# A change to a kernel

A Trainium2 kernel in raw Bass. Each change is traced through the code before it is run; then its result is given, and at the end why.

## The inputs

From the reference program:

~~~python
D_MODEL = 1024
BATCH = 1
SEQ = 256
DEPTH = 1
MEM_LEN = 256
D_CONV = D_MODEL
CONV_KERNEL = 31
D_SHORT = D_MODEL
SHORT_KERNEL = 3
D_POOL = D_MODEL
POOL_WINDOWS = (2, 4, 8, 16)
N_POOL_GROUPS = 4
POOL_GROUP = D_POOL // N_POOL_GROUPS
N_BRANCHES = 3
D_IN_PROJ = 2 * D_CONV + 3 * D_SHORT + D_POOL + N_BRANCHES * D_MODEL
N_XHEADS = 4
XHEAD_DIM = D_MODEL // N_XHEADS
N_EXPERTS = 32
TOP_K = 4
D_EXPERT = D_MODEL
SWIGLU_LIMIT = 7.0
SWIGLU_ALPHA = 1.702
EXPERT_BLOCK = 128
DEEPNORM_ALPHA = float((2 * DEPTH) ** 0.25)
DEEPNORM_BETA = float((8 * DEPTH) ** -0.25)
LN_EPS = 1e-5
DEPTH_2 = 2
HEAD_DIM = 64
N_SB_HEADS = 8
N_MOBA_HEADS = 8
N_ATT_HEADS = N_SB_HEADS + N_MOBA_HEADS
ATT_W = N_ATT_HEADS * HEAD_DIM
SB_QBLOCK = 128
MOBA_BLOCK = 256
MOBA_TOPK = 3
MOBA_QBLOCK = 32
N_RET_HEADS = 4
RET_DK = D_MODEL // N_RET_HEADS
RET_DV = 2 * RET_DK
RET_QK_W = N_RET_HEADS * RET_DK
RET_V_W = N_RET_HEADS * RET_DV
RET_CHUNK = 128
D_FF = -(-8 * D_MODEL // 768) * 256
def setup_inputs(seed=0):
    out = dict(first_inputs(seed))
    for name, value in second_inputs(seed + 1).items():
        if name != "x":
            out[name + "_2"] = value
    return out
def setup_inputs(seed=0):
    import zlib
    import numpy as np
    out = dict(_drawn_inputs(seed))
    spreads = {}
    factors = {'mem_ln_g': 4.962,
     'mem_ln_b': 2.891,
     'ln_a_b': 4.214,
     'b_a_out': 3.791,
     'b_gu': 8.0,
     'b_down': 8.0,
     'ret_gn_2': 2.883}
    for name, (base, spread) in spreads.items():
        noise = np.random.default_rng([zlib.crc32(name.encode()), seed]).standard_normal(out[name].shape)
        drawn = base * np.exp(spread * noise) if base else spread * noise
        out[name] = __import__('jax').numpy.asarray(drawn.astype(out[name].dtype))
    for name, factor in factors.items():
        out[name] = (out[name] * factor).astype(out[name].dtype)
    return out
~~~

## The kernel

This version passes the check below. Parts that the changes do not touch are left out, as marked.

~~~python
from contextlib import ExitStack
import concourse.bass as bass
import numpy as np
from concourse import mybir
F32 = mybir.dt.float32
F32R = mybir.dt.float32r
I32 = mybir.dt.int32
U32 = mybir.dt.uint32
ALU = mybir.AluOpType
ACT = mybir.ActivationFunctionType
AX_X = mybir.AxisListType.X
P = 128
D = 1024
T = 256
DC = D // P
TT = T // P
# ... lines 17 to 26 left out
NEXP, TOPK = 32, 4
CAP = 64
# ... lines 29 to 55 left out
CONST1 = [("ident", P), ("later", P), ("before", P), ("slot", P), ("band", len(WINDOWS) * BAND), ("router_b", NEXP)]
# ... lines 57 to 75 left out
class Plan:
# ... lines 77 to 87 left out
    def tile(self, parts):
        t = Tile(parts)
        t.n = len(self.tiles)
        t.slot = (t.n + self.shift) % RING
        self.loaded[t.slot] += 16 * len(parts) - (16 if t.n < 2 else 0)
        t.loaded = self.loaded[t.slot]
# ... lines 94 to 97 left out
    def block(self, parts, rows=D, token=False, before_last=None, by_half=False, wide=False):
# ... lines 99 to 108 left out
        for k0 in range(0, rows, D):
            k1 = min(k0 + D, rows)
            cut, at = [], 0
            for w, c0, n in parts:
                cut.append((w[k0:k1, c0:c0 + n], at, (k1 - k0) // P))
                at += n
            if before_last and k1 == rows:
                before_last()
            t = self.tile(cut)
            for j in range(2):
                u = Unit()
                u.n, u.tile, u.j, u.token = len(self.units), t, j, token
                u.kc = (k1 - k0) // P // (2 if token else 1)
# ... lines 122 to 144 left out
def build_program(nc, a, consts1, consts2, decay, params, rows, gates_out, out):
    with ExitStack() as ctx:
# ... lines 147 to 149 left out
        def sem(name):
            if name not in sems:
                sems[name] = ctx.enter_context(nc.semaphore(name))
            return sems[name]
# ... lines 154 to 194 left out
        def k1(name, n=P):
            return c1[:, C1[name]:C1[name] + n]
        ident = k1("ident")
# ... lines 198 to 349 left out
        last_of = {plan.tiles[n].slot: n for n in range(N1)}
# ... lines 351 to 370 left out
        first_held = [UNDER, SPARE, RING + 1, EARLY] + first_slots + [RING, FRONT, SPLIT]
        steady_from = NEXP // 2
        first_tiles = sorted((taken(e, part), e, part) for e in range(steady_from + 1) for part in range(6))
        first_tiles = first_tiles[0:taken(steady_from + 1, 0)]
        places, loads, held_by, extra, step = {}, [0] * len(held_loaded), {}, 0, 0
        for n, e, part in first_tiles:
            while (first_held[step % len(first_held)] >= ERING and extra == EXTRA_USES) or (
                    first_held[step % len(first_held)] in (SPLIT, EARLY) and step >= len(first_held)):
                step += 1
            b = first_held[step % len(first_held)]
            step, extra = step + 1, extra + (ERING <= b < SPLIT)
            loads[b] += 1
            places[e, part] = b, loads[b], held_by.get(b)
            held_by[b] = n
        def is_steady(e, part):
            return places[e, part][0] == steady[part] and taken(e, part) - places[e, part][2] == 6
        rounds_out = min(e for e in range(steady_from) if all(
            is_steady(m, part) for m in range(e + 2, steady_from) for part in range(RING)) and all(
            is_steady(m, part) for m in range(e + 1, steady_from) for part in (RING, RING + 1)))
        behind = [0] * len(held_loaded)
        for part, b in enumerate(steady):
            behind[b] = steady_from - 1 - places[steady_from - 1, part][1]
        def place(e, part):
            if isinstance(e, int):
                b, n = places[e, part][0:2]
                return b, n + behind[b]
            return steady[part], e
        last_slots = first_slots[0:2]
        def at(t):
            return ring[t.slot]
        def ahead(g):
            u = plan.unit_of[g]
            return min([u + HIGHS - 1] + [stop for stop in plan.stops if stop >= u])
        def raw_part(u):
            if u.token:
                return at(u.tile)[:, u.k_in:u.k_in + u.kc, :]
            return at(u.tile)[:, 0:u.kc, u.j * HALF:(u.j + 1) * HALF]
        def low_part(u):
            if u.token:
                return ring_low[u.tile.slot][:, u.k_in:u.k_in + u.kc, :]
            return ring_low[u.tile.slot][:, 0:u.kc, u.j * HALF:(u.j + 1) * HALF]
        def high_part(u):
            high = w_high[(u.n + HIGHS - UNITS1) % HIGHS]
            if u.token:
                return high[:, :, :].rearrange("p c n -> p (c n)").rearrange("p (k n) -> p k n", n=COLS)[:, 0:u.kc, :]
            return high[:, 0:u.kc, :]
        def wait_evac(eng, g):
            eng.wait_ge(evac[g % BANKS], g // BANKS + 1)
        def wait_evac_all(eng, blocks):
            gs = [g for b in blocks for g in b.groups]
            for g in gs[-BANKS:]:
                wait_evac(eng, g)
        def half(b):
            return b.rearrange("p (c t) -> p c t", c=2)
        def row(t):
            return t.rearrange("p (o t) -> p o t", o=1).to_broadcast([P, DC, T])
        def cut(o, n):
            return arena[:, o:o + n]
        h_tok, acc = tokens(8), tokens(2)
        e0 = 3 * DC * T
        xg_s, xgT = cut(e0, 512), cut(e0 + 512, 512).rearrange("p (h c j) -> p h c j", h=2, c=4)
        gu_s = [cut(e0 + 1024 + 512 * i, 512) for i in range(2)]
        gu_t = [cut(e0 + 2048 + 512 * i, 512) for i in range(2)]
        sig = [cut(e0 + 3072 + 256 * i, 256) for i in range(2)]
        actT = cut(e0 + 3584, 512).rearrange("p (c j) -> p c j", c=DC)
        last_actT = cut(e0, 512).rearrange("p (c j) -> p c j", c=DC)
        y_s, GT = cut(e0 + 4096, 512), cut(e0 + 4608, 256)
        r0 = e0 + 5248
        Ssel = [cut(r0 + 64 * i, 64) for i in range(2)]
        Gsel = [cut(r0 + 128 + 128 * i, 128) for i in range(2)]
        rw = pc("conv_a_w", 0, 256).rearrange("p (k e) -> p k e", k=DC)
        gateT = cut(r0 + 512, 256)
        bdown = cv_pad[:, :, :].rearrange("p c t -> p (c t)")[:, RH * T:RH * T + D]
        def beside_cut(o, n):
            return cv_pad[:, :, :].rearrange("p c t -> p (c t)")[:, o:o + n]
        def pair32(k):
            return beside_cut(64 * k, 64).rearrange("p (i e) -> p i e", i=2)
        lg, mask, ex, gates, posr = [pair32(k) for k in range(5)]
        top8 = beside_cut(320, 16).rearrange("p (i e) -> p i e", i=2)
        idxf = beside_cut(336, 16).rearrange("p (i e) -> p i e", i=2)
# ... lines 451 to 456 stand in the diff
        behind_split = a_pad[:, :, :].rearrange("p c t -> p (c t)")[:, 2 * D:2 * D + 5 * NEXP]
        gain_sums, shift_sums, part_sum = (behind_split[:, NEXP * k:NEXP * (k + 1)] for k in range(3))
        rw_sums = behind_split[:, 3 * NEXP:5 * NEXP]
        lg_parts = rstd[:, 0:P], rstd[:, P:2 * P]
        lg_bank, lg_whole = (bank[5], bank[4]), (bank[6], bank[5])
        idx = sb("idx", [P, 2, 8], U32)
        nrounds = sb("nrounds", [P, 2], I32)
        c2 = a_pad[:, :, :].rearrange("p c t -> p (c t)")
        soft_t = [c2[:, NC2:NC2 + 768].rearrange("p (h n) -> p h n", h=2),
                  cv_pad[:, :, :].rearrange("p c t -> p (c t)")[:, RH * T:RH * T + 768].rearrange("p (h n) -> p h n", h=2)]
        inner = [t[:, j, :] for t in soft_t for j in range(2)]
        dec = cv_pad[:, :, :].rearrange("p c t -> p (c t)")[:, 0:RH * T].rearrange("p (h t) -> p h t", h=RH)
        def k2(name, n=P):
            return c2[:, C2[name]:C2[name] + n]
        prob = [cut(scratch + 512 * h, 512) for h in range(XHEADS)]
        pT = [cut(DC * T + 512 * h, 512) for h in range(XHEADS)]
        xmax, xneg, xsum, xrec = (small[:, 8 * k:8 * k + 8] for k in range(4))
        bmax, bneg, bsum = ([small[:, 32 + 8 * j + 4 * k:36 + 8 * j + 4 * k] for k in range(2)] for j in range(3))
        stats = small[:, 0:24].rearrange("p (i b s) -> p i b s", i=TT, b=2)
        moments = small[:, 24:28].rearrange("p (i m) -> p i m", i=TT)
        inv, warm = small[:, 30:32], small[:, 63:64]
        late_sum, late_var, late_neg = (small[:, k:k + 1] for k in (32, 33, 34))
        NSB = 8
        attn2, q2, kk2 = big(1), big(3), big(4)
        v2 = big(5).rearrange("p c t -> p (c t)").rearrange("p (i f) -> p i f", i=TT)
        v2r = cut(5 * DC * T, 2 * DC * T).rearrange("p (i f) -> p i f", i=TT)
        hidden = (split_big(3, FC), split_big(3, FC, FC * T), None)
        ret_split = (split_big(3, 16), split_big(5, 16), None)
        def pairs(o, n):
            return [cut(o + 768 * k, 768).rearrange("p (h n) -> p h n", h=2) for k in range(n)]
        a_z, a_e, soft = pairs(6 * DC * T, 4), pairs(6 * DC * T + 3072, 4), pairs(2 * DC * T, 2)
        rope_t = cut(2 * DC * T + 1536, 512)
        ff_s = [cut(DC * T + 512 * i, 512) for i in range(2)]
        ff_h = [cut(DC * T + 1024 + 512 * i, 512) for i in range(2)]
        wide_cross = [half(cut(2 * DC * T + 512 * i, 512)) for i in range(4)]
        def wide_layer(n):
            return n // FC_WIDE + WIDE_FROM
        def wide_bank(n):
            first = gate_up[wide_layer(n)][0].groups[0] % BANKS // 2
            return (pair[0], front[first], front[1 - first])[n % FC_WIDE % 3]
        def wide_parts(n):
            both = wide_bank(n)[:, :].rearrange("p (c s t) -> p s c t", c=2, s=2)
            return both[:, 0, :, :], both[:, 1, :, :]
        ret_x = cut(DC * T, 2 * DC * T).rearrange("p (i f) -> p i f", i=TT)
        ret_g = cut(7 * DC * T, 2 * DC * T).rearrange("p (c t) -> p c t", c=16)
        rot_t = [cut(DC * T + 1024 * i, 1024).rearrange("p (h t) -> p h t", h=RH) for i in range(2)]
        gn_stats = rstd[:, 0:48].rearrange("p (h i s) -> p h i s", h=RH, i=TT)
        gn_moments = rstd[:, 48:64].rearrange("p (h i m) -> p h i m", h=RH, i=TT)
        gn_inv, gn_shift = (rstd[:, 64 + 8 * k:72 + 8 * k].rearrange("p (h i) -> p h i", h=RH) for k in range(2))
        ada_bank = (bank[7], bank[6], bank[6], bank[6], bank[6])
        beside = spare[:, :, :].rearrange("p j n -> p (j n)")
        ada_sums = beside[:, 0:2 * D].rearrange("p (s n) -> p s n", s=4)
        lent = beside.rearrange("p (k n) -> p k n", k=DC)
        cv_flat = cv_pad[:, :, :].rearrange("p c t -> p (c t)")
        parted = (big(1), big(3))
        early_sums = [cv_flat[:, RH * T:RH * T + COLS], cv_flat[:, RH * T + COLS:RH * T + 2 * COLS], ada_acc,
                      cv_flat[:, 0:COLS], ada_acc]
        def ada_cols(s):
            n = len(ADA_SETS[s])
            return ada_bank[s][:, 0:4 * n].rearrange("p (q i) -> p q i", q=4)
        def mod_cols(s):
            i = ADA_SETS[s]
            return [t[:, 4 * i.start:4 * i.stop].rearrange("p (i q) -> p q i", q=4) for t in (mod[:, :], pc("ada_b_2", 0, 96))]
        rows_1, rows_2, rows_3 = (arena[:, k * DC * T:(k + 1) * DC * T] for k in (6, 4, 8))
        row_end = cut(17408, D)
        gate_row = [beside[:, (2 + n % 2) * D:(3 + n % 2) * D] for n in range(4)]
        gated = [cut(DC * T + 512 * i, 512) for i in range(2)]
        junk, sums = cut(DC * T + 1024, D), small[:, 0:4]
        out_tok = tokens(2)
        class Turn:
            count = 0
            def __init__(self, block, src, g, b, dst, scale=None):
                self.block, self.src, self.g, self.b, self.dst, self.scale = block, src, g, b, dst, scale
                self.n = Turn.count
                Turn.count += 1
        splits, split_pieces = {}, [0]
        def split(name, src, high, low, turned=False, whole=False):
            first, pieces = split_pieces[0], 4 if turned else 1 if whole else 2
            splits[name] = (first, pieces, src, high, low)
            split_pieces[0] += pieces
# ... lines 537 to 581 left out
        inv_diag = [k1("before"), k1("slot")]
# ... lines 583 to 589 left out
        def _(sp):
# ... lines 591 to 594 left out
            for k in range(2):
# ... lines 596 to 598 left out
                sp.dma_start(ring[plan.tiles[0].slot][:, chunks_k, first_col:first_col + HALF],
                             first[rows_k, :].rearrange("(k p) n -> p k n", p=P)).then_inc(sem(f"first_cols{k}"), 16)
            def load_tile(t):
# ... lines 602 to 604 left out
                for w, at_col, kc in t.parts[0 if t.n else 1:]:
                    if t.n == 1 and at_col == 0:
                        sp.dma_start(ring[t.slot][:, 0:kc, at_col:at_col + w.shape[1]],
                                     w.rearrange("(k p) n -> p k n", p=P)).then_inc(sem("second_cols"), 16)
                    elif w is None:
                        sp.dma_start(ring[t.slot][:, :, 0:256],
                                     a["pool_w"][0].rearrange("g (k p) n -> p (g k) n", p=P)).then_inc(loaded[t.slot], 16)
                    else:
                        sp.dma_start(ring[t.slot][:, 0:kc, at_col:at_col + w.shape[1]],
                                     w.rearrange("(k p) n -> p k n", p=P)).then_inc(loaded[t.slot], 16)
# ... lines 615 to 680 left out
            def slot_tile(slot):
                for name, value in plan.tiles[last_of[slot]].freed:
                    sp.wait_ge(sem(name), value)
                first_tile(slot)
# ... lines 685 to 716 left out
            for k, slot in enumerate(last_slots):
                sp.wait_ge(sem("tiles_taken"), taken(rest + 1, k) + 1)
                part = 4 - 2 * k
                sp.dma_start(down_held[slot][:, 0:part, :],
                             down_rows(NEXP - 1, k)[:, 0:part, :]).then_inc(held_loaded[slot], 16)
# ... lines 722 to 728 left out
            def read_gate(n, written):
                sp.wait_ge(sem("gate_out"), 16 * written)
                sp.dma_start(gate_row[n], gates_out[n:n + 1, :].to_broadcast([P, D])).then_inc(sem("gate_row"), 16)
            for t in plan.tiles[N1:]:
                if t.n < N1 + RING:
                    k = first_slots.index(t.slot)
                    sp.wait_ge(sem("tiles_taken"), taken(rest + 1, k) + (7 if t.slot in last_slots else 1))
# ... lines 736 to 768 left out
        def _(pe):
# ... lines 770 to 773 left out
            def arrived(t):
                pe.wait_ge(loaded[t.slot], t.loaded)
# ... lines 776 to 978 left out
            def pool_windows(i):
                for k in (2 * i, 2 * i + 1):
                    band = k1("band", len(WINDOWS) * BAND)[:, k * BAND:(k + 1) * BAND]
# ... lines 982 to 1097 left out
            pe.wait_ge(sem("r_mask"), 1)
            pe.matmul(bank[3][:, 0:NEXP], k1("before"), mask[:, 0, :], start=True, stop=True)
            pe.matmul(bank[3][:, NEXP:2 * NEXP], ones[:, :], mask[:, 0, :], start=True, stop=False)
            pe.matmul(bank[3][:, NEXP:2 * NEXP], k1("before"), mask[:, 1, :], start=False,
                      stop=True).then_inc(sem("r_pos"), 1)
            pe.matmul(bank[2][:, 0:NEXP], ones[:, :], mask[:, 0, :], start=True, stop=False)
            pe.matmul(bank[2][:, 0:NEXP], ones[:, :], mask[:, 1, :], start=False, stop=True).then_inc(sem("r_pos"), 1)
# ... lines 1105 to 1261 left out
            def sb_after(p):
# ... lines 1263 to 1267 left out
                for j in range(2):
                    dst, L = heads2[p % 2][:, j, :], a_e[p][:, j, :]
                    pe.matmul(dst[:, 0:T], k1("later"), L[:, 0:T], start=True, stop=False)
                    pe.matmul(dst[:, P:T], ones[:, :], L[:, T:T + P], start=False, stop=True)
                    mm = pe.matmul(dst[:, T:T + P], k1("later"), L[:, T:T + P], start=True, stop=True)
# ... lines 1273 to 1443 left out
        def _(act):
            steps = [0]
            def link(ins):
                steps[0] += 1
                ins.then_inc(sem("act_step"), 1)
                act.wait_ge(sem("act_step"), steps[0])
            highs = [0]
            def high_until(n):
                while highs[0] <= n:
# ... lines 1453 to 1455 left out
                    else:
                        act.wait_ge(loaded[u.tile.slot], u.tile.loaded)
# ... lines 1458 to 1720 left out
            act.wait_ge(sem("r_mask"), 1)
            for i in range(TT):
                ins = nc.scalar.activation(ex[:, i, :], lg[:, i, :], ACT.Exp, bias=negm[:, i:i + 1])
# ... lines 1724 to 1975 left out
        def _(dve):
            steps = [0]
            def link(ins):
                steps[0] += 1
                ins.then_inc(sem("dve_step"), 1)
                dve.wait_ge(sem("dve_step"), steps[0])
# ... lines 1982 to 1995 left out
            def bcast(b, n):
                return b.rearrange("p (o t) -> p o t", o=1).to_broadcast([P, n, T])
# ... lines 1998 to 2109 left out
            def early_sum(n):
                for _ in range(n):
# ... lines 2112 to 2115 left out
                    if k == 0:
                        if i in LENT:
                            dve.wait_ge(sem("lent_in"), 16 * (LENT.index(i) + 1))
                        else:
                            dve.wait_ge(loaded[ada[i].slot], ada[i].loaded)
# ... lines 2121 to 2212 left out
            V.tensor_reduce(rows4[:, :], ident.rearrange("p (g i) -> p i g", g=4)[:, 0:ADA_WIDTH, :], AX_X, ALU.add).then_inc(sem("consts_set"), 1)
# ... lines 2214 to 2304 left out
                return V.scalar_tensor_tensor(out=gscale[:, DC * k:DC * (k + 1)],
                                              in0=mod[:, first + DC * j:first + DC * (j + 1)],
                                              scalar=1.0, in1=pc("norm_gains_2", DC * k, DC), op0=ALU.add,
                                              op1=ALU.mult)
            def x_max(h):
                dve.wait_ge(sem("x_scores"), h + 1)
                link(V.tensor_reduce(xmax[:, 2 * h:2 * h + 2], half(bank[h][:, :]), AX_X, ALU.max))
                V.tensor_scalar(xneg[:, 2 * h:2 * h + 2], xmax[:, 2 * h:2 * h + 2], -XD ** -0.5, None,
                                ALU.mult).then_inc(sem("x_max"), 1)
            def x_scale(h):
                dve.wait_ge(sem("x_exp"), h + 1)
                link(V.reciprocal(xrec[:, 2 * h:2 * h + 2], xsum[:, 2 * h:2 * h + 2]))
                for i in range(TT):
                    ins = V.tensor_scalar(half(prob[h])[:, i, :], half(prob[h])[:, i, :],
                                          xrec[:, 2 * h + i:2 * h + i + 1], None, ALU.mult)
                ins.then_inc(sem("x_prob"), 1)
            low_until(units_of(xq[1])[1])
            early_sum(8)
            def per_expert(name):
                return pc(name, 0, DC).rearrange("p (k o) -> p k o", o=1).to_broadcast([P, DC, NEXP])
            V.tensor_reduce(part_sum, ident.rearrange("p (g i) -> p i g", g=4), AX_X, ALU.add)
            dve.wait_ge(sem("router_in"), 32)
            V.tensor_tensor(rw_shift, rw, per_expert("ln2_b"), ALU.mult)
            link(V.tensor_tensor(rw, rw, per_expert("ln2_g"), ALU.mult))
            V.tensor_reduce(rw_sums[:, 0:NEXP], rw.rearrange("p k e -> p e k"), AX_X, ALU.add)
            V.tensor_reduce(rw_sums[:, NEXP:2 * NEXP], rw_shift.rearrange("p k e -> p e k"), AX_X,
                            ALU.add).then_inc(sem("r_weights"), 1)
            x_max(0)
            x_max(1)
            x_scale(0)
            x_max(2)
            x_scale(1)
            x_max(3)
            x_scale(2)
            x_scale(3)
            low_until(units_of(xo[0])[0])
            split_low("attn", (0,))
            low_until(units_of(xo[0])[1])
            split_low("attn", (1,))
            dve.wait_ge(sem("r_logits"), 1)
            dve.wait_ge(sem("c1_in"), 16)
            V.tensor_scalar(gain_sums, bank[6][:, 0:NEXP], -1.0, None, ALU.mult)
            link(V.tensor_tensor(shift_sums, bank[6][:, NEXP:2 * NEXP], k1("router_b", NEXP), ALU.add))
            dve.wait_ge(sem("rows_in"), 32)
            g2, b2 = rows_2[:, 0:D], rows_2[:, D:2 * D]
            for o, b in enumerate(xo):
                for i, g in enumerate(b.groups):
                    low_until(plan.unit_of[g] if o else min(ahead(g), units_of(*xo)[-1]))
                    dve.wait_ge(sem("mm_done"), plan.done[g])
                    x = x_tok[:, i, 512 * o:512 * (o + 1)]
                    V.tensor_tensor(x, x, bank[g % BANKS][:, :], ALU.add).then_inc(evac[g % BANKS], 1)
                    wait_evac(dve, g)
                    if o and i:
                        turned = turn_2.groups[1]
                        dve.wait_ge(sem("mm_done"), plan.done[turned])
                        V.tensor_copy(x2_first[1], bank[turned % BANKS][:, :]).then_inc(evac[turned % BANKS], 1)
                    measure(i, o, x_tok)
                    if o:
                        spread(i)
                        dve.wait_ge(sem("spread"), spreads[0])
                        V.scalar_tensor_tensor(out=h_tok[:, i, :], in0=x_tok[:, i, :], scalar=moments[:, i, 0:1], in1=g2,
                                               op0=ALU.subtract, op1=ALU.mult).then_inc(sem("centred"), 1)
            for i in range(TT):
                invert(i)
                dve.wait_ge(sem("r_logits"), i + 2)
                link(V.scalar_tensor_tensor(out=lg[:, i, :], in0=gain_sums, scalar=moments[:, i, 0:1],
                                            in1=lg_whole[i][:, 0:NEXP], op0=ALU.mult, op1=ALU.add))
                link(V.scalar_tensor_tensor(out=lg[:, i, :], in0=lg[:, i, :], scalar=inv[:, i:i + 1], in1=shift_sums,
                                            op0=ALU.mult, op1=ALU.add))
            def finish_hidden(i):
                dve.wait_ge(sem("centred"), i + 1)
                V.scalar_tensor_tensor(out=h_tok[:, i, :], in0=h_tok[:, i, :], scalar=inv[:, i:i + 1], in1=b2,
                                       op0=ALU.mult, op1=ALU.add).then_inc(sem("h_tok"), 1)
            slot = k1("slot")
            def select(it):
                for i in range(TT):
                    ins = V.tensor_scalar(Ssel[i], slot[:, 0:CAP], pos_of[:, i, bass.ds(it, 1)], None, ALU.is_equal)
                ins.then_inc(sem("m_sel"), 1)
            for i in range(TT):
                ins = V.max(top8[:, i, :], lg[:, i, :])
# ... lines 2385 to 2403 stand in the diff
                                        scalar=-FAR, in1=mask, op0=ALU.add, op1=ALU.mult))
            def positions(r):
                return V.tensor_scalar(pos_of[:, :, NEXP * r:NEXP * (r + 1)], posr, FAR - r * CAP, None, ALU.add)
            link(positions(0))
            select(0)
            finish_hidden(1)
            dve.wait_ge(sem("r_pos"), 2)
            V.tensor_reduce(cmax[:, 0:1], bank[2][:, 0:NEXP], AX_X, ALU.max)
            dve.wait_ge(sem("r_exp"), 1)
            link(V.tensor_tensor(ex, ex, mask, ALU.mult))
            link(V.tensor_reduce(den[:, 0:2], ex, AX_X, ALU.add))
            link(V.reciprocal(rden[:, 0:2], den[:, 0:2]))
            for i in range(TT):
                ins = V.tensor_scalar(gates[:, i, :], ex[:, i, :], rden[:, i:i + 1], None, ALU.mult)
            ins.then_inc(sem("r_gates"), 1)
            dve.wait_ge(sem("m_gather"), 1)
            select(1)
            dve.wait_ge(sem("r_gates"), 1)
            for r in range(T // CAP):
                V.tensor_copy(gate_of[:, :, NEXP * r:NEXP * (r + 1)], gates)
            for r in range(1, T // CAP):
                positions(r)
            link(V.tensor_scalar(over[:, 0:1], cmax[:, 0:1], float(CAP), 1.0, ALU.is_gt, ALU.add))
            for k in range(2, T // CAP):
                link(V.tensor_scalar(over[:, 1:2], cmax[:, 0:1], float(k * CAP), None, ALU.is_gt))
                link(V.tensor_tensor(over[:, 0:1], over[:, 0:1], over[:, 1:2], ALU.add))
            link(V.tensor_scalar(over[:, 1:2], over[:, 0:1], float(NEXP), -2.0, ALU.mult, ALU.add))
            V.tensor_copy(nrounds[:, :], over[:, 0:2]).then_inc(sem("rounds_ready"), 1)
            dve.wait_ge(sem("ada_reduced"), 1)
            mod_0, bias_0 = mod_cols(0)
            link(V.tensor_tensor(mod_0, ada_cols(0), bias_0, ALU.add))
            scales(0)
            scales(1).then_inc(sem("mod_ready"), 1)
            for q in range(4):
                i, f = q // 2, slice((q % 2) * 512, (q % 2 + 1) * 512)
                V.tensor_scalar(acc[:, i, f], h_tok[:, i, f], ALPHA, None, ALU.mult).then_inc(sem("m_acc"), 1)
            dve.wait_ge(sem("m_acc"), 4)
            dve.wait_ge(sem("rounds_ready"), 1)
            def select_gated(it):
                for i in range(TT):
                    ins = V.tensor_scalar(Gsel[i], slot, pos_of[:, i, bass.ds(it, 1)], gate_of[:, i, bass.ds(it, 1)],
                                          ALU.is_equal, ALU.mult)
                ins.then_inc(sem("m_gsel"), 1)
            def activate(it, b, dst=actT, first=2):
                tv = gu_t[b].rearrange("p (c j) -> p c j", c=8)
                gate = gu_t[b].rearrange("p (c g j) -> p c g j", c=4, g=2)[:, :, 0, :]
                up = gu_t[b].rearrange("p (c g j) -> p c g j", c=4, g=2)[:, :, 1, :]
                e = it % NEXP
                bias = par[:, bass.ds(e * 16 + (PCOL["b_gu"] + 8 * b), 8)].rearrange(
                    "p (c o) -> p c o", o=1).to_broadcast([P, 8, CAP])
                dve.wait_ge(sem("m_guturn"), it * 2 + (b + 1))
                V.tensor_tensor(tv, bank[first + b][:, :].rearrange("p (c j) -> p c j", c=8), bias,
                                ALU.add).then_inc(sem("m_vec"), 1)
                dve.wait_ge(sem("m_vec"), it * 6 + (3 * b + 1))
                V.tensor_scalar(gate, gate, LIMIT, None, ALU.min).then_inc(sem("m_gate"), 1)
                V.tensor_scalar(up, up, LIMIT, -LIMIT, ALU.min, ALU.max).then_inc(sem("m_vec"), 1)
                dve.wait_ge(sem("m_vec"), it * 6 + (3 * b + 2))
                dve.wait_ge(sem("m_gate"), it * 2 + (b + 1))
                V.scalar_tensor_tensor(out=up, in0=up, scalar=1.0, in1=gate, op0=ALU.add,
                                       op1=ALU.mult).then_inc(sem("m_vec"), 1)
                dve.wait_ge(sem("m_vec"), it * 6 + (3 * b + 3))
                dve.wait_ge(sem("m_sig"), it * 2 + (b + 1))
                V.tensor_tensor(dst[:, 4 * b:4 * b + 4, :], up, sig[b].rearrange("p (c j) -> p c j", c=4),
                                ALU.mult).then_inc(sem("m_act"), 1)
            def accumulate(e):
                for q in range(4):
                    dve.wait_ge(sem("m_scatter"), e * 4 + (q + 1))
                    i, f = q // 2, slice((q % 2) * 512, (q % 2 + 1) * 512)
                    V.tensor_tensor(acc[:, i, f], acc[:, i, f], bank[4 + q][:, :], ALU.add).then_inc(sem("m_acc"), 1)
                dve.wait_ge(sem("m_acc"), e * 4 + 8)
            activate(0, 0)
            activate(0, 1)
            rest = dve.value_load(nrounds[0:1, 1:2], min_val=NEXP - 2, max_val=T // CAP * NEXP - 2)
            with dve.Fori(0, rest) as e:
                dve.wait_ge(sem("m_gather"), e + 2)
                select(e + 2)
                select_gated(e)
                activate(e + 1, 0)
                activate(e + 1, 1)
                accumulate(e)
# ... lines 2484 to 2522 left out
            def masks(name):
                return k2(name).rearrange("p (h k j) -> p h k j", h=1, k=1).to_broadcast([P, 2, 2, P])
# ... lines 2525 to 2530 left out
            def ada_sum(n):
                for _ in range(n):
# ... lines 2533 to 2536 left out
                    if k == 0:
                        dve.wait_ge(loaded[t.slot], t.loaded)
# ... lines 2539 to 2570 left out
            def soft_mask(m):
# ... lines 2572 to 2578 left out
                V.tensor_reduce(bmax[k][:, 0:2], soft[k][:, :, 0:P], AX_X, ALU.max)
                link(V.tensor_reduce(bmax[k][:, 2:4], soft[k][:, :, P:P + T], AX_X, ALU.max))
                V.tensor_scalar(bneg[k], bmax[k], -HD ** -0.5, None, ALU.mult).then_inc(sem("b_max"), 1)
            def soft_scale(m):
# ... lines 2583 to 2585 left out
                for i in range(2):
                    s = soft[k][:, :, P * i:P + 2 * P * i]
                    r = bsum[k][:, 2 * i:2 * i + 2].rearrange("p (h o) -> p h o", o=1).to_broadcast([P, 2, P + P * i])
# ... lines 2589 to 2826 left out
def _constants():
    i = np.arange(P)
    t = np.arange(T)
    one = {
# ... lines 2831 to 2833 left out
        "slot": np.tile(np.arange(CAP), (P, 2)),
# ... lines 2835 to 2881 left out
~~~

## The check

Each version is built for the chip and then run in the instruction-level simulator with its race detector on. The run must end, and the outputs must be finite and agree with the reference within bounds. A version can fail by a data race, a semaphore race, a deadlock, NaN or inf, wrong values, a read of memory that it has not written, or a refusal by the build. The simulator fills memory that was never written with NaN and refuses most reads of bytes that still belong to an earlier tile. The race detector takes semaphore waits and drains, with what follows from them, as order. Queue order serves between TensorE's matmuls and transposes, except in the row-tile case below; on another engine it does not order a compute instruction's write after an earlier compute instruction's read, whatever the distance. It also counts as data races, when nothing orders them, two engines on one PSUM bank and 32-partition quadrant, reads included; two matmuls from different row tiles of one tiling mode into one bank and quadrant; and two Pool instructions in which different Q7 cores both read or both write the same 16 partitions, the cores being counted from each operand's start partition. A wait on an engine's compute instruction covers its earlier compute instructions. Most reads of SBUF or PSUM bytes last written under another tensor's name are refused, padding included.

## Change 1, to the kernel above

~~~diff
--- before.py
+++ after.py
@@ -451,6 +451,7 @@
         negm, den, rden, cmax, over = (beside_cut(352 + 2 * k, 2) for k in range(5))
         MAXIT = T // CAP * NEXP
         pos_of, gate_of = (beside_cut(384 + 256 * k, 2 * MAXIT).rearrange("p (i e) -> p i e", i=2) for k in range(2))
+        is_choice = beside_cut(384, TT * TOPK * NEXP).rearrange("p (i k e) -> p i k e", i=TT, k=TOPK)
         band = c1[:, C1["band"]:C1["band"] + len(WINDOWS) * BAND]
         x2_first, x2_second = (beside_cut(512, 512), beside_cut(0, 512)), (band[:, 512:1024], beside_cut(512, 512))
         rw_shift = band[:, 512:768].rearrange("p (k e) -> p k e", k=DC)
@@ -2385,19 +2386,13 @@
             link(ins)
             for i in range(TT):
                 V.max_index(idx[:, i, :], top8[:, i, :], lg[:, i, :])
-            link(V.tensor_scalar(negm[:, 0:2], top8[:, :, 0:1].rearrange("p i e -> p (i e)"), -1.0, None, ALU.mult))
+            V.tensor_scalar(negm[:, 0:2], top8[:, :, 0:1].rearrange("p i e -> p (i e)"), -1.0, None, ALU.mult)
             link(V.tensor_copy(idxf, idx[:, :, :]))
-            for k in range(TOPK):
-                for i in range(TT):
-                    if k == 0:
-                        ins = V.tensor_scalar(mask[:, i, :], k1("slot", NEXP), idxf[:, i, 0:1], None, ALU.is_equal)
-                    else:
-                        ins = V.scalar_tensor_tensor(out=mask[:, i, :], in0=k1("slot", NEXP),
-                                                     scalar=idxf[:, i, k:k + 1], in1=mask[:, i, :],
-                                                     op0=ALU.is_equal, op1=ALU.add)
-                if k < TOPK - 1:
-                    link(ins)
-            ins.then_inc(sem("r_mask"), 1)
+            chosen = [TT, TOPK, NEXP]
+            link(V.tensor_tensor(
+                is_choice, k1("slot", NEXP).rearrange("p (i k e) -> p i k e", i=1, k=1).to_broadcast([P] + chosen),
+                idxf[:, :, 0:TOPK].rearrange("p i (k e) -> p i k e", e=1).to_broadcast([P] + chosen), ALU.is_equal))
+            V.tensor_reduce(mask, is_choice.rearrange("p i k e -> p i e k"), AX_X, ALU.add).then_inc(sem("r_mask"), 1)
             finish_hidden(0)
             dve.wait_ge(sem("r_pos"), 1)
             link(V.scalar_tensor_tensor(out=posr, in0=bank[3][:, 0:2 * NEXP].rearrange("p (i e) -> p i e", i=2),
~~~

### Trace

1. The diff in order.
- Hunk 1 adds the name `is_choice = beside_cut(384, TT * TOPK * NEXP)`, a [P, 2, 4, 32] view of `cv_pad`. No new space is taken.
- Hunk 2a removes `link(...)` from the `negm` instruction. `link` is the increment of `dve_step` plus the Vector queue's wait for it.
- Hunk 2b keeps `link(V.tensor_copy(idxf, idx[:, :, :]))`.
- Hunk 2c removes eight mask instructions over k = 0..3, i = 0..1, with three `link`s and the `r_mask` increment.
- Hunk 2d adds one linked `V.tensor_tensor` into `is_choice` and one `V.tensor_reduce` into `mask`, which carries the `r_mask` increment.

2. Columns of `is_choice`. TT = T // P = 2, so the length is 2·4·32 = 256 and the columns are 384..639. MAXIT = 256 // 64 · 32 = 128, so `pos_of` is also 384..639 and `gate_of` is 640..895. `is_choice` therefore lies exactly over `pos_of`. `mask` = `pair32(1)` is 64..127, `top8` 320..335, `idxf` 336..351, and `negm` through `cmax` 352..361. No operand of the new instructions overlaps another. All are parts of `cv_pad`, so the tensor name does not change.

3. Does `positions(0)` overwrite `is_choice` while the reduce still reads it? The reduce increments `r_mask`. TensorE runs `pe.wait_ge(sem("r_mask"), 1)`, then matmuls ending in `.then_inc(sem("r_pos"), 1)`. The Vector queue runs `dve.wait_ge(sem("r_pos"), 1)` before `posr` and `link(positions(0))`. The reduce has therefore completed before the first write of `pos_of`. The later `positions(r)` come after that as well. Closed by the `r_pos` wait.

4. Are there earlier users of columns 384..639? `x2_first` is at 512..1023 and 0..511, and `x2_second[1]` at 512..1023. These are written around the router's logits. Before `lg[:, i, :]` is formed, the Vector queue waits for `r_logits` at i + 2, that is 2 and then 3. The TensorE code that increments `r_logits` is left out, so its last read of `x2_second[1]` cannot be quoted. The printed part is consistent: `lg` at 0..63 already overwrites `x2_first[1]` at this stage. No fault is visible here.

5. Values of the new compare. `slot` is `np.tile(np.arange(CAP), (P, 2))`, so its first 32 columns hold 0..31. It is viewed as [P,1,1,32] and broadcast to [P,2,4,32]. `idxf[:, :, 0:TOPK]` is [P,2,4] with steps 8 and 1; it becomes [P,2,4,1] and is broadcast over 32 with step 0. Element (i,k,e) is 1 exactly when e equals choice k of token tile i. For i = 0, k = 0 it writes columns 384..415; for i = 0, k = 3, 480..511; for i = 1, k = 3, 608..639. All are inside the range.

6. Values of the reduce. The input "p i e k" has free steps 128, 1, 32 and counts 2, 32, 4. AX_X sums the innermost k. The output `mask` is [P,2,32], the sum of four equalities, which is what the removed loop accumulated. All is fp32, and sums of 0 and 1 are exact.

7. Legality. Every operand is in SBUF and starts at partition 0, so the two tensor inputs share a quadrant. Each has three free dims, which fits the three 3-D patterns that the Trainium skill's scalar-operand page gives for `tensor_tensor`. For the reduce's three free dims the Trainium skill does not say, but the SBUF page describes an operand as a 4-D layout with the partition count held separately. No refusal follows.

8. The order `idxf` → `is_choice` → `mask`: the copy into `idxf` is linked, so the compare reads finished values. The compare is linked, so the reduce reads finished values. `lg` and `top8` were finished by the linked writes above them. Closed by the two `link`s.

9. `negm` without its link. Its reader is `nc.scalar.activation(ex..., bias=negm[:, i:i + 1])` after `act.wait_ge(sem("r_mask"), 1)`. The wait is met by the reduce, and a wait on an engine's compute instruction covers its earlier compute instructions. `negm` is safe for its own reader.

10. What else did that link cover? The sequence is now:
- `V.max_index(idx[:, 0, :], ...)`, no increment;
- `V.max_index(idx[:, 1, :], ...)`, no increment;
- `V.tensor_scalar(negm...)`, no increment;
- `link(V.tensor_copy(idxf, idx[:, :, :]))`.
The copy reads all of `idx`, whose 16 columns both `max_index` instructions write. Formerly the wait inside `link(negm)` stood before the copy, and it covered both `max_index`. Now the last wait before the copy is the one after `top8`, which precedes the `max_index` instructions. The wait in `link(copy)` comes after the copy is issued.

11. Does anything else order write and read of `idx`? No semaphore wait of the Vector queue stands between them, and no drain. The Trainium skill's Vector page warns that the pipeline flush does not make a same-engine read after a write safe. It also says one intervening Vector operation removed the staleness measured there, and `negm` does intervene. So silicon might return right values. The check, however, takes waits and drains as order, and gives queue order only to TensorE.

12. Test against the passing code. The removed loop wrote `mask[:, 0, :]`, then `mask[:, 1, :]`, and linked before the next k read `mask[:, 0, :]`, although one instruction stood between. That agrees with needing a wait, though it does not prove how a gap of one instruction is judged. One printed pair runs without a wait: `rw_shift` reads `rw` and the next instruction writes it. That is a write after a read by an instruction that also reads `rw`, and it is not taken as a licence for `idx`.

13. Semaphore counts. `link` counts through `steps[0]`, so fewer links lower the increments and the awaited values together. `r_mask` still receives one increment. No deadlock or semaphore race follows.

14. Weighing. The aliasing of `pos_of` closes through `r_mask` and `r_pos`, and the values of the mask are unchanged. What remains is the copy reading `idx` with no wait after the two `max_index` writes. This pair is unordered on every schedule. The forecast is a data race on `idx`; the residual doubt is whether the intervening `negm` counts as sufficient distance.

Verdict before the run: it fails with a data race (chance of passing: 17 in 100).

### Result

The version failed with a data race.

~~~text
RaceCondition: Single-core race (core 0)
READ(idx) without proper synchronization with prior op WRITE(idx) which is DVE instruction #550, but this READ is only synchronized with DVE instructions through #549.
Prior Instruction I-12141 : DVE MaxIndex wait:S[dve_step]>=24 out=[dt.uint32@idx_set:[[16, 128], [1, 8]]] in=[dt.float32@cv_pad_set+320:[[2064, 128], [1, 8]], dt.float32@cv_pad_set:[[2064, 128], [1, 32]]] 
Current Instruction I-12144 : DVE TensorCopy out=[dt.float32@cv_pad_set+336:[[2064, 128], [1, 16]]] in=[dt.uint32@idx_set:[[16, 128], [1, 16]]]  update:S[dve_step]++1
~~~

## Trying a fix

Steps 10 and 11 found this fault: #550 is `max_index` for i = 0, I-12144 the copy into `idxf`, ordered only through #549. The wait must follow both `max_index` writes; restoring `link` on `negm`, the line at fault, supplies it with one edit.

~~~diff
--- before.py
+++ after.py
@@ -2387,5 +2387,5 @@
             for i in range(TT):
                 V.max_index(idx[:, i, :], top8[:, i, :], lg[:, i, :])
-            V.tensor_scalar(negm[:, 0:2], top8[:, :, 0:1].rearrange("p i e -> p (i e)"), -1.0, None, ALU.mult)
+            link(V.tensor_scalar(negm[:, 0:2], top8[:, :, 0:1].rearrange("p i e -> p (i e)"), -1.0, None, ALU.mult))
             link(V.tensor_copy(idxf, idx[:, :, :]))
             chosen = [TT, TOPK, NEXP]
~~~

The wait on `negm` covers both earlier `max_index` instructions, so the copy reads finished `idx`. `link` raises its increment and its awaited count together. The remaining risk is `is_choice` over columns 512 to 639, written before `r_mask`: earlier readers of `x2_first[0]` and `x2_second[1]` are likely covered by `r_logits` at 3, but that code is left out. The copy and the compare are linked, so a pass is likely. Chance of passing: 88 in 100.

The patched version passed the check.

The pass confirms that the wait restored on `negm` cures the order on `idx`. It adds no more order than the passing kernel had, and gives up only the dropped `link`; `is_choice`, the broadcast compare and the reduce stay. A `link` on the second `max_index` would also serve, untested. The forecast's word on `r_logits` guessed at left-out lines: the pass shows no race there but not which wait orders it. The patched version was not run on a chip.

## Why change 1 failed

The deciding rule is the check's: between Vector instructions, order comes from waits and drains, not from the queue. Before the change, the wait inside `link(V.tensor_scalar(negm...))` protected `idx`, because a wait on an engine's compute instruction covers its earlier compute instructions.

Harm on a chip is unclear: two instructions follow the first index write before the copy, one the second, and one intervening operation removed the measured staleness that step 11 cites.

The trace in hindsight. The forecast was right. Step 10 decided it: "the last wait before the copy is the one after `top8`".

The failing run settles, for the check, the doubt of steps 12 and 14: the pair it named has two instructions between write and read, the second `max_index` and `negm`, and that distance did not help. The write for i = 1, with one instruction between, was not reported separately.

The patched version keeps the `pos_of` overlay, the broadcast operands and the reduce, and passes, so the conclusions of steps 3 and 5 to 8 hold in the simulator. Step 4 rested partly on left-out `r_logits` increments; the pass shows no race there. Step 2 has a slip without effect: columns 352..361 run from `negm` through `over`, and `cmax` ends at 359.

To carry over. When a wait is dropped because its own instruction's result is not needed next, list every earlier read and write of that engine that the wait also covered, here among them the two `max_index` writes, and find another wait or drain before the first later access that conflicts with each.
